# A change to a kernel

A Trainium2 kernel in Tile. Each change is traced through the code before it is run; then its result is given, and at the end why.

## The inputs

From the reference program:

~~~python
D_MODEL = 1024
BATCH = 1
SEQ = 512
DEPTH = 1
SB_HEADS = 8
SB_HEAD_DIM = 64
SB_WIDTH = SB_HEADS * SB_HEAD_DIM
Q_BLOCK = 128
RW_HEADS = 8
RW_HEAD_DIM = 64
RW_WIDTH = RW_HEADS * RW_HEAD_DIM
DECAY_LORA = 64
ICLR_LORA = 64
GATE_LORA = 128
GN_EPS = 64e-5
D_FF = 4 * D_MODEL
PLE_DIM = 256
NORM_EPS = 1e-6
SB_COLS = 3 * SB_WIDTH
RW_COLS = 3 * RW_WIDTH + DECAY_LORA + ICLR_LORA + GATE_LORA
GATE_COLS = 2 * D_MODEL
IN_COLS = SB_COLS + RW_COLS + GATE_COLS
kernel_name = "hybrid_stickbreak_rwkv7_gated_block"
_drawn_inputs = setup_inputs
def setup_inputs(seed: int = 0) -> dict:
    key = jax.random.key(seed)
    ks = jax.random.split(key, 26)
    nrm = lambda k, shape, fan_in: jax.random.normal(k, shape, jnp.float32) * (fan_in ** -0.5)
    gain = lambda k, shape: 1.0 + 0.02 * jax.random.normal(k, shape, jnp.float32)
    L = DEPTH
    return {
        "x": jax.random.normal(ks[0], (BATCH, SEQ, D_MODEL), jnp.float32),
        "p": jax.random.normal(ks[1], (DEPTH, BATCH, SEQ, PLE_DIM), jnp.float32),
        "attn_norm_g": gain(ks[2], (L, D_MODEL)),
        "w_in": nrm(ks[3], (L, D_MODEL, IN_COLS), D_MODEL),
        "shift_mu": jax.random.uniform(ks[4], (L, RW_COLS), jnp.float32, 0.0, 1.0),
        "decay_w0": jax.random.uniform(ks[5], (L, RW_WIDTH), jnp.float32, -3.0, 1.0),
        "decay_w2": 0.5 * nrm(ks[6], (L, DECAY_LORA, RW_WIDTH), DECAY_LORA),
        "iclr_a0": 0.1 * jax.random.normal(ks[7], (L, RW_WIDTH), jnp.float32),
        "iclr_a2": 0.5 * nrm(ks[8], (L, ICLR_LORA, RW_WIDTH), ICLR_LORA),
        "gate_g2": nrm(ks[9], (L, GATE_LORA, RW_WIDTH), GATE_LORA),
        "k_k": 0.85 + 0.02 * jax.random.normal(ks[10], (L, RW_WIDTH), jnp.float32),
        "k_a": gain(ks[11], (L, RW_WIDTH)),
        "r_k": 0.1 * jax.random.normal(ks[12], (L, RW_HEADS, RW_HEAD_DIM), jnp.float32),
        "ln_x_w": gain(ks[13], (L, RW_WIDTH)),
        "ln_x_b": 0.01 * jax.random.normal(ks[14], (L, RW_WIDTH), jnp.float32),
        "w_up_sb": nrm(ks[15], (L, SB_WIDTH, D_MODEL), SB_WIDTH),
        "w_up_rw": nrm(ks[16], (L, RW_WIDTH, D_MODEL), RW_WIDTH),
        "w_out": nrm(ks[17], (L, D_MODEL, D_MODEL), D_MODEL),
        "mlp_norm_g": gain(ks[18], (L, D_MODEL)),
        "w_ff1": nrm(ks[19], (L, D_MODEL, D_FF), D_MODEL),
        "w_ff2": nrm(ks[20], (L, D_FF, D_MODEL), D_FF),
        "ple_norm_g": gain(ks[21], (L, D_MODEL)),
        "w_ple_gate": nrm(ks[22], (L, D_MODEL, D_MODEL), D_MODEL),
        "w_ple_proj": nrm(ks[23], (L, PLE_DIM, D_MODEL), PLE_DIM),
        "final_norm_g": gain(ks[24], (D_MODEL,)),
    }
def setup_inputs(seed=0):
    import zlib
    import numpy as np
    out = dict(_drawn_inputs(seed))
    spreads = {}
    factors = {'attn_norm_g': 4.111,
     'decay_w2': 4.08,
     'iclr_a0': 4.384,
     'k_k': 200.0,
     'k_a': 8.0,
     'ln_x_w': 200.0,
     'ln_x_b': 200.0,
     'mlp_norm_g': 23.814,
     'ple_norm_g': 200.0,
     'final_norm_g': 23.02,
     'p': 16.207,
     'w_ple_gate': 34.358,
     'w_ple_proj': 16.116}
    for name, (base, spread) in spreads.items():
        noise = np.random.default_rng([zlib.crc32(name.encode()), seed]).standard_normal(out[name].shape)
        drawn = base * np.exp(spread * noise) if base else spread * noise
        out[name] = __import__('jax').numpy.asarray(drawn.astype(out[name].dtype))
    for name, factor in factors.items():
        out[name] = (out[name] * factor).astype(out[name].dtype)
    return out
~~~

## The kernel

This version passes the check below. Parts that the changes do not touch are left out, as marked.

~~~python
from contextlib import ExitStack, nullcontext
from itertools import cycle, islice
import numpy as np
import concourse.bass as bass
import concourse.tile as tile
from concourse import mybir
from concourse._compat import with_exitstack
F32 = mybir.dt.float32
F32R = mybir.dt.float32r
BF16 = mybir.dt.bfloat16
AF = mybir.ActivationFunctionType
ALU = mybir.AluOpType
PSUM = bass.MemoryType.PSUM
DRAM = bass.MemoryType.DRAM
P = 128
T = 512
D = 1024
KT = D // P
HP = 4
C = 64
NC = T // C
CP = NC // 2
# ... lines 23 to 27 left out
for _name, _w in (("attn_g", 8), ("mlp_g", 8), ("ple_g", 8), ("final_g", 8), ("mu", 14), ("w0", 4), ("a0", 4),
# ... lines 29 to 32 left out
U_PLE, U_QKV, U_RW, U_GSB, U_GRW, U_UPSB, U_UPRW, U_OUT, U_FF1, U_FF2, U_GATE = range(11)
UNITS = {U_PLE: 2, U_QKV: 12, U_RW: 14, U_GSB: 8, U_GRW: 8, U_UPSB: 4, U_UPRW: 4, U_OUT: 8, U_FF1: 32, U_FF2: 32, U_GATE: 8}
UBASE = {}
_n = 0
for _u, _w in UNITS.items():
    UBASE[_u] = _n
# ... lines 39 to 41 left out
def make_consts():
# ... lines 43 to 47 left out
    parts[K_ONE] = np.full((P, P), 1.0 / D)
# ... lines 49 to 58 left out
    parts[K_CAUS] = np.where(i[:, None] >= i[None, :], -1e30, 0.0)
    off, n = {}, 0
    for k in sorted(parts):
        off[k] = n
        n += parts[k].shape[1]
    return np.ascontiguousarray(np.concatenate([parts[k] for k in sorted(parts)], 1).astype(np.float32)), off
CONSTS, COFF = make_consts()
NCONST = COFF[K_BO]
PADX = 504
PAD = 180
@with_exitstack
def tile_block(ctx: ExitStack, tc: tile.TileContext, xT, xt, pT, wts, lora, cols_d, gfin_d, consts_d, out, dbg=None):
    nc = tc.nc
    act, dve, pool, pe, sync = nc.scalar, nc.vector, nc.gpsimd, nc.tensor, nc.sync
    HALVES = (slice(0, 64), slice(64, 128))
    def r32(ap):
        return ap.bitcast(F32)
# ... lines 76 to 82 stand in the diff
    cst = const.tile([P, NCONST], F32, name="cst")
    cols = const.tile([P, NCOLS], F32, name="cols")
    bones = const.tile([P, P], F32R, name="bones")
    omm = const.tile([P, 14], F32, name="omm")
    const.tile([P, PAD], F32, name="pad")
    lora_w = const.tile([P, 1024], F32, name="lora_w")
    w2a2, g2 = lora_w[:, 0:512], lora_w[:, 512:1024]
    def cc(k, w):
        return cst[:, COFF[k]:COFF[k] + w]
    ident, onesd = cc(K_ID, P), cc(K_ONE, P)
    def col(name, i):
        return cols[:, COLS[name] + i:COLS[name] + i + 1]
    LNEXP = "natural_log_exp_and_others"
    act.preload_act_table_set(LNEXP)
    seq = []
    for hp in range(HP):
        seq += [(U_QKV, hp), (U_QKV, 4 + hp), (U_QKV, 8 + hp)]
    seq += [(U_RW, 12), (U_RW, 13)]
    def mixes(hp):
        return [(U_RW, 4 + hp), (U_RW, hp), (U_RW, 8 + hp)]
    FILL = [mixes(1) + [(U_GSB, 0), (U_GSB, 1)], mixes(2) + [(U_GSB, 2), (U_GSB, 3)], mixes(3) + [(U_GSB, 4), (U_GSB, 5)],
            [(U_GSB, 6), (U_GSB, 7)] + [(U_GRW, m) for m in range(4)],
# ... lines 105 to 116 stand in the diff
    AHEAD = 3
    homes = {}
    sources = {}
    def unit(i):
        return wts[UBASE[seq[i][0]] + seq[i][1]]
    def load_to(n):
# ... lines 123 to 129 stand in the diff
        while state["i"] < min(n, len(seq)):
# ... lines 131 to 137 stand in the diff
                hi = wpool.tile([P, 1024], F32R, name="w_hi")
                lo = wpool.tile([P, 1024], F32R, name="w_lo")
            act.copy(out=hi, in_=raw)
            dve.tensor_tensor(out=lo, in0=raw, in1=r32(hi), op=ALU.subtract)
            ready.setdefault(seq[i], []).append((hi, lo))
    def weights(*u):
        assert seq[state["used"]] == u, (seq[state["used"]], u)
        state["used"] += 1
        fetch_to(state["used"])
        state["due"] = 3
        return ready[u].pop(0)
    def mm3(ps, w, base, rhs, k, first, last, t=slice(0, T)):
        hi, lo = w
        xh, xl = rhs
        wh, wl = hi[:, base + k * P:base + (k + 1) * P], lo[:, base + k * P:base + (k + 1) * P]
        pe.matmul(ps, wh, xh[:, k, t], start=first, stop=False)
        pe.matmul(ps, wh, xl[:, k, t], start=False, stop=False)
        pe.matmul(ps, wl, xh[:, k, t], start=False, stop=last)
        step()
    def step():
        state["due"] -= 1
        if state["due"] == 0:
            fetch_to(state["used"] + AHEAD - 1, 1)
    def rows3(ps, w, rhs, tt, k, first, last, cs=slice(0, 512)):
        xh, xl = (r[:, :, tt * P:(tt + 1) * P] for r in rhs)
        for j in range(2):
            wh, wl = (p_.rearrange("p (j f) -> p j f", j=2)[:, j, cs] for p_ in w)
            pe.matmul(ps, xh[:, k + j], wh, start=first and j == 0, stop=False, skip_group_check=True)
            pe.matmul(ps, xh[:, k + j], wl, start=False, stop=False, skip_group_check=True)
            pe.matmul(ps, xl[:, k + j], wh, start=False, stop=last and j == 1, skip_group_check=True)
            step()
    def product(ps, w, rhs, nk=KT, base=0, t=slice(0, T)):
        for k in range(nk):
            mm3(ps, w, base, rhs, k, k == 0, k == nk - 1, t)
    def product_steps(ps, w, rhs):
        for k in range(KT):
            mm3(ps, w, 0, rhs, k, k == 0, k == KT - 1)
            yield
    def split(hi, lo, src):
        act.copy(out=hi, in_=src)
        dve.tensor_tensor(out=lo, in0=src, in1=r32(hi), op=ALU.subtract)
    def sum_squares(pool_, src, k, ssum):
# ... lines 180 to 182 left out
        sq = pool_.tile([P, T], F32, name="sq", bufs=2)[:, 0:src.shape[-1]]
        act.activation(out=sq, in_=src, func=AF.Square)
        if k == 1:
            dve.scalar_tensor_tensor(out=ssum, in0=sq, scalar=NORM_EPS * D / P, in1=ssum, op0=ALU.add, op1=ALU.add)
        else:
            dve.tensor_tensor(out=ssum, in0=ssum, in1=sq, op=ALU.add)
    def root(r, n, v):
        vi, ri = v.bitcast(mybir.dt.int32), r.bitcast(mybir.dt.int32)
        dve.tensor_scalar(out=ri, in0=vi, scalar1=1, scalar2=None, op0=ALU.logical_shift_right)
        dve.tensor_scalar(out=ri, in0=ri, scalar1=-1.0, scalar2=float(0x5f3759df), op0=ALU.mult, op1=ALU.add)
        for _ in range(3):
            dve.tensor_tensor(out=n, in0=r, in1=r, op=ALU.mult)
            dve.scalar_tensor_tensor(out=n, in0=n, scalar=-0.5, in1=v, op0=ALU.mult, op1=ALU.mult)
            dve.scalar_tensor_tensor(out=r, in0=n, scalar=1.5, in1=r, op0=ALU.add, op1=ALU.mult)
    def rsqrt(r, nt, src):
# ... lines 198 to 201 left out
        dve.scalar_tensor_tensor(out=r, in0=nt, scalar=1.5, in1=r, op0=ALU.add, op1=ALU.mult)
        return square
    def rstd_of(pool_, ps, ssum, r=None):
        n = ssum.shape[-1]
        pe.matmul(ps, onesd, ssum, start=True, stop=True)
        if r is None:
            r = pool_.tile([P, T], F32, name="rstd", bufs=2)[:, 0:n]
        nt = pool_.tile([P, T], F32, name="nt", bufs=1)[:, 0:n]
        state["square"] = rsqrt(r, nt, ps)
# ... lines 211 to 215 left out
    pa = sP.enter_context(tc.tile_pool(name="pa", bufs=1))
    psm = ctx.enter_context(tc.tile_pool(name="psm", bufs=2, space=PSUM))
    with ExitStack() as sA:
        h_hi = pa.tile([P, KT, T], F32R, name="h_hi")
        h_lo = pa.tile([P, KT, T], F32R, name="h_lo")
        h = (h_hi, h_lo)
        rs = pa.tile([P, T], F32, name="rs")
        def drive(*parts):
            parts = [list(p_) for p_ in parts]
            todo = [[n, g_, 0] for n, g_ in parts if n]
            while todo:
                t = min(todo, key=lambda x: (x[2] + 0.5) / x[0])
                t[2] += 1
                if next(t[1], "end") == "end":
                    todo.remove(t)
        t12 = pa.tile([P, T], F32, name="t12")
        t13 = pa.tile([P, T], F32, name="t13")
        def mixed(i, dst):
            w = weights(U_RW, i)
            ps = psm.tile([P, T], F32, name="ps_m")
            yield from product_steps(ps, w, h)
            u = pa.tile([P, T], F32, name="u", tag="gg", bufs=2)
            dve.tensor_tensor(out=u, in0=ps, in1=rs, op=ALU.mult)
            act.activation(out=dst, in_=u, func=AF.Copy, scale=omm[:, i:i + 1])
            dve.scalar_tensor_tensor(out=dst[:, 1:T], in0=u[:, 0:T - 1], scalar=col("mu", i),
                                     in1=dst[:, 1:T], op0=ALU.mult, op1=ALU.add)
        mix = {}
        def mixed_unit(i):
            mix[i] = pa.tile([P, T], F32, name="mix", bufs=4)
# ... lines 245 to 250 left out
        with ExitStack() as s1:
            p1 = s1.enter_context(tc.tile_pool(name="p1", bufs=2))
# ... lines 253 to 255 left out
            ZB = [0, 512, 1024, 896]
# ... lines 257 to 261 left out
            for _ in range(12):
# ... lines 263 to 265 left out
            raws = [wpool.tile([P, 1024], F32, name="w_raw", bufs=2) for _ in range(2)]
            first_w = [[wpool.tile([P, 1024], F32R, name=n) for n in ("w_hi", "w_lo")] for _ in range(2)]
            xs_in = {}
            def first_weights(i, part):
                cs = slice(part * 512, part * 512 + 512)
                sync.dma_start(out=raws[i][:, cs], in_=unit(i)[:, cs])
                split(first_w[i][0][:, cs], first_w[i][1][:, cs], raws[i][:, cs])
            def first_x(k):
# ... lines 274 to 277 left out
                dve.scalar_tensor_tensor(out=h_lo[:, k, :], in0=xs_in[k][1], scalar=col("attn_g", k), in1=r32(h_hi[:, k, :]),
                                         op0=ALU.mult, op1=ALU.subtract)
# ... lines 280 to 286 left out
            for k in range(4, KT):
                first_x(k)
            loaded.extend(raws)
            state["i"] = 2
            for i in range(2):
                ready[seq[i]] = [tuple(first_w[i])]
            fetch_to(3)
            for k in range(KT):
                sum_squares(p1, xs_in[k][1], k, ssum)
            sync.dma_start(out=cst, in_=consts_d[:, 0:NCONST])
            first = p1.tile([P, 4 * P], F32, name="first", tag="sums", bufs=1)
            sync.dma_start(out=first, in_=consts_d[:, NCONST:NCONST + 4 * P])
            tri, neg = (p1.tile([P, P], F32R, name=n, bufs=1) for n in ("tri", "neg"))
            ident_b, caus_b = (p1.tile([P, P], BF16, name=n, bufs=1) for n in ("ident_b", "caus_b"))
            def c1(k):
                return first[:, COFF[k] - NCONST:COFF[k] - NCONST + P]
# ... lines 303 to 307 left out
            def projected(hp, i, ps):
                if i == 0:
# ... lines 310 to 313 left out
                    for hh, (sl, ot) in enumerate((HALVES, HALVES[::-1])):
                        act.copy(out=qq[hh][sl], in_=t[sl])
                        pool.tensor_copy(out=qq[hh][ot], in_=t[sl])
                        dve.tensor_tensor(out=ql[hh][sl], in0=t[sl], in1=r32(qq[hh][sl]), op=ALU.subtract)
                    heads[hp] = [qq, ql]
                elif i == 1:
                    t = p1.tile([P, T], F32, name="kT", tag="qkv", bufs=3)
                    dve.tensor_tensor(out=t, in0=ps, in1=rs, op=ALU.mult)
                    kk = [p1.tile([P, T], F32R, name=f"kk{hh}") for hh in range(2)]
                    for hh, (sl, ot) in enumerate((HALVES, HALVES[::-1])):
                        act.copy(out=kk[hh][sl], in_=t[sl])
                        dve.tensor_tensor(out=kk[hh][ot], in0=t[sl], in1=r32(kk[hh][sl]), op=ALU.subtract)
                    heads[hp].append(kk)
# ... lines 327 to 330 left out
            def token_major(hp, t):
                ps = psm.tile([P, T], F32, name="ps_m")
# ... lines 333 to 335 left out
                ps4 = ps.rearrange("p (j h d) -> p j h d", j=4, h=2)
                act.copy(out=vv[:, :, :, 0, :], in_=ps4)
                dve.tensor_tensor(out=vv[:, :, :, 1, :], in0=ps4, in1=r32(vv[:, :, :, 0, :]), op=ALU.subtract)
                heads[hp] += [vv, p1.tile([P, T], F32, name="oo", bufs=1)]
            def projections(hp, which=range(3)):
                for i in which:
                    w = weights(U_QKV, i * 4 + hp)
                    ps = psm.tile([P, T], F32, name="ps_m") if (hp, i) > (1, 0) else ps_z()
# ... lines 344 to 346 left out
            def z(zt, j, lo=0, n=None):
                b = 0 if j == 0 else (2 if j == 2 else 1)
                s = ZB[j] - BANKS[b][0] + lo
                n = ZN[j] - lo if n is None else n
                return zt[b][:, s:s + n]
            def scores(hp, hh, got):
                qq, ql, kk = heads[hp][:3]
# ... lines 354 to 358 left out
                for b, js in BLOCKS:
                    zt[b] = ps_z()
                    for j in js:
                        s = slice(j * P, (j + 1) * P)
                        pe.matmul(z(zt, j), kk[hh][:, s], qq[hh][:, j * P:T], start=j < 3, stop=False, skip_group_check=True)
                        pe.matmul(z(zt, j), kk[hh][:, s], ql[hh][:, j * P:T], start=False, stop=False, skip_group_check=True)
# ... lines 365 to 370 left out
                    dve.scalar_tensor_tensor(out=e, in0=zt[b][:, :n], scalar=0.0, in1=e, op0=ALU.max, op1=ALU.add)
                    split(sph[:, s:s + n], spl[:, s:s + n], e)
                    if b == 1:
                        sums = p1.tile([P, 512], F32, name="sums", bufs=1)
                        hi, lo = (p1.tile([P, 640], F32R, name=name) for name in ("sums_hi", "sums_lo"))
                        for to, i in ((0, 2), (256, 1)):
                            for part, d in ((sph, hi), (spl, lo)):
                                pool.tensor_copy(out=d[:, to:to + P], in_=part[:, ZB[i]:ZB[i] + P])
                        dve.tensor_tensor(out=sums[:, 0:P], in0=sp[:, ZB[2] + P:ZB[2] + 2 * P], in1=sp[:, ZB[3]:ZB[3] + P], op=ALU.add)
                        split(hi[:, P:2 * P], lo[:, P:2 * P], sums[:, 0:P])
                        for c, other in ((0, sp[:, ZB[2]:ZB[2] + P]), (P, sums[:, 0:P])):
                            dve.tensor_tensor(out=sums[:, 256 + c:384 + c], in0=sp[:, ZB[1] + P + c:ZB[1] + 2 * P + c], in1=other, op=ALU.add)
                        pool.tensor_copy(out=hi[:, 384:640], in_=sums[:, 256:512])
                        pool.tensor_tensor(out=lo[:, 384:640], in0=sums[:, 256:512], in1=r32(hi[:, 384:640]), op=ALU.subtract)
                        got["later"] = hi, lo
                    yield
            def attend(hp, hh, got):
# ... lines 388 to 393 left out
                def output(js):
                    for j in js:
                        for part in (wh, wl):
                            pe.matmul(ps_o[:, j * P:T], vv[:, j, hh, :, :].rearrange("p a d -> p (a d)"),
                                      part[:, ZB[j]:ZB[j] + ZN[j]], start=j == 2 and part is wh, stop=j == 0 and part is wl,
                                      skip_group_check=True)
                before = ()
                for b, js in BLOCKS:
                    s, n = BANKS[b]
                    for part in (sph, spl):
                        pe.matmul(zt[b][:, :n], tri, part[:, s:s + n], start=False, stop=False, skip_group_check=True)
                    j = js[0]
                    for part, later in zip((sph, spl), got["later"]):
                        after = (later[:, 256:640], later[:, 0:256], part[:, ZB[3]:ZB[3] + P])[j]
# ... lines 408 to 413 left out
                    before = js
# ... lines 415 to 423 left out
            pss = [psm.tile([P, T], F32, name="ps_m") for _ in range(2)]
# ... lines 425 to 443 left out
            def early():
                for hp in range(1, HP):
                    yield from projections(hp)
                yield from early_mixes()
# ... lines 448 to 467 left out
        with ExitStack() as s2:
            p2 = s2.enter_context(tc.tile_pool(name="p2", bufs=1))
# ... lines 470 to 473 left out
            with tc.issue_after(state["exp"].ins):
                load = act.preload_act_table_set("sigmoid_and_others")
# ... lines 476 to 486 left out
            NBIG, NMID = 9, 3
# ... lines 488 to 525 left out
            def fill(u, i):
# ... lines 527 to 530 left out
                if u == U_UPSB:
# ... lines 532 to 539 left out
                    for m in range(2):
                        ga = tmp()
# ... lines 542 to 551 left out
                ps = psm.tile([P, T], F32, name="ps_m")
# ... lines 553 to 561 left out
            def prepare(hp, got):
# ... lines 563 to 567 left out
                with tc.issue_after(state["load"].ins):
# ... lines 569 to 572 left out
                with tc.issue_after(state["load"].ins):
# ... lines 574 to 582 left out
                state["norm"] = rsqrt(rr, sq, rn)
# ... lines 584 to 602 left out
                dve.scalar_tensor_tensor(out=ke, in0=ke, scalar=1.0, in1=k_, op0=ALU.add, op1=ALU.mult)
# ... lines 604 to 637 left out
                for g in range(2):
                    yield
                    pss = [ps_gen() for _ in range(2)]
                    for c in range(4):
                        cp, q = g * 2 + c // 2, c % 2
                        for hh, sl in enumerate(HALVES):
                            pe.matmul(pss[hh][:, c * P:(c + 1) * P], BK[sl, 2 * cp + 1 - q, :, :].rearrange("p s t -> p (s t)"),
                                      Q[sl, cp, 1 + 2 * q:3 + 2 * q, :], start=True, stop=True)
                    for hh in range(2):
                        ps4 = pss[hh].rearrange("p (cp s t) -> p cp s t", cp=2, s=4)
                        pk = slice(hh * 4 + 2 * g, hh * 4 + 2 * g + 2)
                        dve.tensor_tensor(out=LM[:, pk], in0=ps4[:, :, 1:3, :],
                                          in1=strict.rearrange("p (o u t) -> p o u t", o=1, u=1).broadcast_to([P, 2, 2, C]),
                                          op=ALU.mult)
                        dve.tensor_tensor(out=DE[:, hh, g * 4:g * 4 + 4, :].rearrange("p (cp q) t -> p cp q t", q=2),
                                          in0=ps4[:, :, 0::3, :],
# ... lines 654 to 673 left out
                for r, rows in enumerate(QUADS):
# ... lines 675 to 677 left out
                dve.tensor_reduce(out=L8, in_=own8.rearrange("p k (b i) -> p k i b", b=4), axis=mybir.AxisListType.X, op=ALU.add)
# ... lines 679 to 686 left out
                for r, rows in enumerate(QUADS):
                    dve.transpose(out=N[rows], in_=LM[rows, :, r // 2, r % 2 * 32:r % 2 * 32 + 32])
                dve.tensor_tensor(out=N, in0=N, in1=o8.broadcast_to([P, 8, 32]), op=ALU.mult)
                for i in range(7):
# ... lines 691 to 693 left out
                    dve.tensor_tensor(out=Xt[:, :, i + 1:8], in0=Xt[:, :, i + 1:8], in1=t, op=ALU.add)
# ... lines 695 to 697 left out
                for r, rows in enumerate(QUADS):
# ... lines 699 to 708 left out
                dve.tensor_tensor(out=X, in0=ps[:, :, 0], in1=X, op=ALU.add)
                yield
                ps = times(slice(0, 1))
                dve.tensor_tensor(out=X, in0=ps[:, :, 0], in1=X, op=ALU.add)
# ... lines 713 to 732 left out
                for cp in range(CP):
                    for hh in range(2):
                        j = cp * 2 + hh
                        for q, (own, oth) in enumerate((HALVES, HALVES[::-1])):
# ... lines 737 to 741 left out
                W = p2.tile([P, CP, 2, C], F32, name="W", tag="mid", bufs=NMID)
                for g in range(2):
# ... lines 744 to 748 left out
                    ps4 = ps.rearrange("p (c h x) -> p c h x", c=2, h=2)
                    act.copy(out=W[:, g * 2:g * 2 + 2], in_=ps4[:, :, :, C:P])
                    act.copy(out=UV0[:, g * 2:g * 2 + 2], in_=ps4[:, :, :, 0:C])
                yield
                ps = ps_gen()
                for cp in range(CP):
                    pe.transpose(out=ps[:, cp * P:(cp + 1) * P], in_=W[:, cp].rearrange("p h x -> p (h x)"), identity=ident)
                act.copy(out=Q[:, :, 0::5, :], in_=ct(ps))
                got.update(Q=Q, DE=DE, UV=UV, UV0=UV0, BKt=BKt, gc_=gc_, bon=bon)
            def scan(hp, got):
# ... lines 759 to 761 left out
                S = None
                for c in range(NC):
                    yield
                    cp, q = c // 2, 1 - c % 2
                    half, oth = HALVES[q], HALVES[1 - q]
                    psu = ps_chain()
                    if S is None:
                        pool.tensor_copy(out=UV[half, cp, q, :], in_=UV0[half, cp, :, :].rearrange("p h x -> p (h x)"))
                    else:
                        pe.matmul(psu[:, 0:P], Q[:, cp, 4 * q:4 * q + 2, :].rearrange("p s t -> p (s t)"), S, start=True, stop=True)
                        dve.tensor_tensor(out=UV[half, cp, q, :], in0=psu[half, 0:P],
                                          in1=UV0[half, cp, :, :].rearrange("p h x -> p (h x)"), op=ALU.add)
                    if c < NC - 1:
# ... lines 775 to 780 left out
                        if S is None:
                            for sl in HALVES:
                                dve.tensor_scalar(out=Sn[sl, sl], in0=ps[sl, 0:C], scalar1=gc[sl], scalar2=None, op0=ALU.mult)
                        else:
                            Sg = p2.tile([P, C], F32, name="Sg", bufs=4)
                            for sl in HALVES:
                                pool.tensor_scalar(out=Sg[sl], in0=S[sl, sl], scalar1=gc[sl], scalar2=None, op0=ALU.mult)
                                dve.scalar_tensor_tensor(out=Sn[sl, sl], in0=ps[sl, 0:C], scalar=gc[sl], in1=Sg[sl],
                                                         op0=ALU.mult, op1=ALU.add)
                    for hh in range(2):
                        sl = HALVES[hh]
                        pe.matmul(psu[oth, sl], DE[:, hh, 2 * cp + q, :], UV[:, cp, q, sl], start=S is None, stop=True, skip_group_check=True)
                    act.copy(out=y[oth, cp, :], in_=psu[oth, 0:P])
                    if c < NC - 1:
                        S = Sn
# ... lines 796 to 800 left out
                dve.tensor_reduce(out=st[:, 0, :], in_=y3, axis=mybir.AxisListType.X, op=ALU.add)
                dve.scalar_tensor_tensor(out=y3, in0=each(0), scalar=-1.0 / C, in1=y3, op0=ALU.mult, op1=ALU.add)
                sq = p2.tile([P, CP, P], F32, name="sq2", tag="gn", bufs=2)
                act.activation(out=sq, in_=y, func=AF.Square)
                dve.tensor_reduce(out=st[:, 1, :], in_=sq.rearrange("p c (h x) -> p (c h) x", h=2), axis=mybir.AxisListType.X, op=ALU.add)
                dve.tensor_scalar(out=st[:, 1, :], in0=st[:, 1, :], scalar1=1.0 / C, scalar2=GN_EPS, op0=ALU.mult, op1=ALU.add)
# ... lines 807 to 814 left out
                dve.tensor_tensor(out=yf, in0=yf, in1=bon, op=ALU.add)
                ps = ps_chain()
                pe.matmul(ps, g2[:, csl], t13, start=True, stop=True)
                dve.tensor_tensor(out=o_rw[:, hp, :], in0=yf, in1=ps, op=ALU.mult)
                if orw:
                    split(orw[0][:, hp, :], orw[1][:, hp, :], o_rw[:, hp, :])
            def filling(units):
                for u in units:
                    yield from fill(*u)
            got = [{} for _ in range(HP)]
            for st in range(HP + 1):
                parts = [(len(FILL[st]) * KT, filling(FILL[st]))]
                if st < HP:
                    parts.append((28, prepare(st, got[st])))
                if st > 0:
                    parts.append((11, scan(st - 1, got[st - 1])))
                drive(*parts)
# ... lines 832 to 838 stand in the diff
    COLHALF = (slice(0, 512), slice(512, D))
    ps4 = ctx.enter_context(tc.tile_pool(name="ps4", bufs=6, space=PSUM))
# ... lines 841 to 851 stand in the diff
        for kp in range(KT // 2):
            ps = ps_main().rearrange("p (j t) -> p j t", j=2)
            for j in range(2):
                for t in range(2):
                    k = kp * 2 + j
                    pe.transpose(out=ps[:, j, t * P:(t + 1) * P], in_=xs[:, half * 2 + t, k * P:(k + 1) * P], identity=ident)
            for j in range(2):
                k = kp * 2 + j
                t2 = slice(half * 256, half * 256 + 256)
                act.activation(out=hx[0][:, k, t2], in_=ps[:, j], func=AF.Copy, scale=col(gname, k))
                dve.scalar_tensor_tensor(out=hx[1][:, k, t2], in0=ps[:, j], scalar=col(gname, k), in1=r32(hx[0][:, k, t2]),
                                         op0=ALU.mult, op1=ALU.subtract)
    def embeddings(tts, w, dst):
        for tt in tts:
            ps = ps_main()
            rows3(ps, w, pin, tt, 0, True, True)
            act.copy(out=dst(tt), in_=ps)
    def norm_of(pool_, name):
        st = pool_.tile([P, 3, TT], F32, name=name)
        sq = pool_.tile([P, D], F32, name="sqj", tag="T2a")
        for tt in range(TT):
            act.activation(out=sq, in_=xs[:, tt, :], func=AF.Square, accum_out=st[:, 0, tt:tt + 1])
# ... lines 874 to 890 stand in the diff
                act.activation(out=gb, in_=gb, func=AF.Sigmoid)
            if m % 2 == 0:
                w = weights(U_UPRW, m // 2)
            ps = ps_main()
# ... lines 895 to 927 stand in the diff
        for tt in range(TT):
            dg = p4.tile([P, P], F32, name="dg", bufs=2)
# ... lines 930 to 939 stand in the diff
            r = lower[m] = p4.tile([P, T], F32, name="rk", bufs=4)
        else:
            r = p4.tile([P, T], F32, name="r")
        dve.scalar_tensor_tensor(out=r, in0=ps, scalar=0.0, in1=rs2, op0=ALU.max, op1=ALU.mult)
        act.activation(out=r, in_=r, func=AF.Square)
        sums = const.tile([P, 4, HT], F32, name="sums", tag="lora_w")
        lo_, hi_ = r[:, 0:HT], r[:, HT:T]
        if m < 4:
            split(fA11[0][:, m], fA11[1][:, m], lo_)
# ... lines 949 to 1002 stand in the diff
            if qd == 0 and m < 2:
                continue
            if qd == 0 and m == 2:
                spread()
# ... lines 1007 to 1039 stand in the diff
    r4 = p4.tile([P, 3, TT], F32, name="r4")
    def gated(ps, tt, cs, i):
        n = ps.shape[-1]
        t = p4.tile([P, T], F32, name="t4", bufs=3)[:, 0:n]
        s_ = act.activation(out=t, in_=ps, func=AF.Sigmoid, scale=r3[:, tt:tt + 1])
        dve.tensor_tensor(out=t, in0=t, in1=ple[:, tt, cs], op=ALU.mult)
        dve.tensor_tensor(out=xs[:, tt, cs], in0=xs[:, tt, cs], in1=t, op=ALU.add)
        sq = p4.tile([P, T], F32, name="sq4", bufs=2)[:, 0:n]
        if i == 2:
            with tc.issue_after(s_.ins):
                act.preload_act_table_set(LNEXP)
            return s_, dve.scalar_tensor_tensor(out=sq, in0=xs[:, tt, cs], scalar=1.0, in1=xs[:, tt, cs], op0=ALU.mult, op1=ALU.mult,
                                                accum_out=s4[:, tt, i:i + 1])
        else:
            act.activation(out=sq, in_=xs[:, tt, cs], func=AF.Square, accum_out=s4[:, tt, i:i + 1])
    def finished(tt, after=None):
        v, r, n = (r4[:, i, tt:tt + 1] for i in range(3))
        dve.tensor_reduce(out=v, in_=s4[:, tt, :], axis=mybir.AxisListType.X, op=ALU.add)
        dve.tensor_scalar(out=v, in0=v, scalar1=1.0 / D, scalar2=NORM_EPS, op0=ALU.mult, op1=ALU.add)
        (root if tt < TT - 1 else rsqrt)(r, n, v)
        with tc.issue_after(after[0].ins) if after else nullcontext():
            act.activation(out=xg[tt], in_=xg[tt], func=AF.Copy, scale=r)
        sync.dma_start(out=out[:, tt, COLHALF[0]], in_=xg[tt])
        o = p4.tile([P, T], F32, name="o", bufs=3)
        with tc.issue_after(after[1].ins) if after else nullcontext():
# ... lines 1065 to 1071 stand in the diff
        dve.tensor_tensor(out=xg[tt], in0=xs[:, tt, COLHALF[0]], in1=gfin[:, COLHALF[0]], op=ALU.mult)
    ws = [weights(U_GATE, 4 + kk) for kk in range(4)]
    for tt in range(TT):
        parts = (slice(0, 512),) if tt < TT - 1 else (slice(0, 256), slice(256, 512))
        for i, cs in enumerate(parts):
            ps = ps_main()
            for kk in range(4):
                rows3(ps[:, cs], ws[kk], hx, tt, kk * 2, kk == 0, kk == 3, cs)
            last = gated(ps[:, cs], tt, slice(512 + cs.start, 512 + cs.stop), 1 + i)
        if tt > 0:
            finished(tt - 1, last)
    finished(TT - 1)
def layout(i):
    a = {k: np.asarray(v) for k, v in i.items()}
    def feat(x):
        return np.ascontiguousarray(x.T.reshape(-1, P, T).transpose(1, 0, 2))
    def units(w):
        k, m = w.shape
# ... lines 1090 to 1099 left out
    parts = {
        U_PLE: rows(a["w_ple_proj"][0]),
# ... lines 1102 to 1107 left out
        U_OUT: rows(a["w_out"][0]),
        U_FF1: units(a["w_ff1"][0]),
        U_FF2: np.concatenate([rows(ff2[q * 1024:(q + 1) * 1024]) for q in range(4)], 0),
        U_GATE: rows(a["w_ple_gate"][0]),
    }
    wts = np.ascontiguousarray(np.concatenate([parts[u] for u in UNITS], 0))
    lora = np.ascontiguousarray(np.concatenate(
        [np.concatenate([a["decay_w2"][0], a["iclr_a2"][0]], 0), a["gate_g2"][0]], 1))
    vecs = {"attn_g": a["attn_norm_g"], "mlp_g": a["mlp_norm_g"], "ple_g": a["ple_norm_g"], "final_g": a["final_norm_g"],
# ... lines 1117 to 1119 left out
    return {"in_xT_dram": feat(a["x"][0]), "in_xt_dram": np.ascontiguousarray(a["x"][0].reshape(-1, P, D).transpose(1, 0, 2)),
            "in_pT_dram": feat(a["p"][0, 0]), "in_wts_dram": wts, "in_lora_dram": lora,
            "in_cols_dram": cols, "in_gfin_dram": np.ascontiguousarray(np.broadcast_to(a["final_norm_g"], (P, D))),
            "in_consts_dram": CONSTS}
def kernel(**inputs):
# ... lines 1125 to 1129 left out
    args.append(nc.dram_tensor("out_0_dram", (P, T // P, D), F32, kind="ExternalOutput").ap())
# ... lines 1131 to 1134 left out
    return np.ascontiguousarray(got.transpose(1, 0, 2)).reshape(1, T, D)
~~~

## The check

Each version is built for the chip and then run in the instruction-level simulator with its race detector on. The run must end, and the outputs must be finite and agree with the reference within bounds. A version can fail by a data race, a semaphore race, a deadlock, NaN or inf, wrong values, a read of memory that it has not written, or a refusal by the build. The simulator fills memory that was never written with NaN and refuses most reads of bytes that still belong to an earlier tile. Tile gives a tile its slot at its first write; tiles of one tag take their slots in the order in which the code first writes them, while other ready work may be reordered; a deadlock over slots is found when the kernel is built.

## Change 1, to the kernel above

~~~diff
--- before.py
+++ after.py
@@ -76,7 +76,7 @@
     const = ctx.enter_context(tc.tile_pool(name="const", bufs=1))
     wpool = ctx.enter_context(tc.tile_pool(name="wpool", bufs=3))
     dpool = ctx.enter_context(tc.tile_pool(name="dpool", bufs=1, space=DRAM))
-    ple_d = dpool.tile([P, T // P, 512], F32, name="ple_d")
+    ple_d = dpool.tile([P, T // P, D], F32, name="ple_d")
     o_sb = dpool.tile([P, HP, T], F32, name="o_sb")
     gates = dpool.tile([P, 2 * KT, T], F32, name="gates")
     upsb = dpool.tile([P, KT, T], F32, name="upsb")
@@ -105,12 +105,13 @@
             [(U_GRW, m) for m in range(4, 8)] + [(U_UPSB, m) for m in range(4)]]
     seq += mixes(0) + sum(FILL, [])
     seq += [(U_UPRW, m) for m in range(4)]
-    seq += [(U_OUT, m) for m in range(8)]
-    seq += [(U_PLE, 0)]
+    def sevenths(u, qd, which=range(7)):
+        return [(u, qd, i, p_) for i in which for p_ in range(2)]
+    seq += sevenths(U_OUT, 0, (0, 1)) + [(U_PLE, 0)] + sevenths(U_OUT, 0, range(2, 7))
+    seq += [(U_PLE, 1)]
     for qd in range(4):
         seq += [(U_FF1, qd * 8 + m) for m in range(8)]
-        seq += [(U_FF2, qd, i, p_) for i in range(7) for p_ in range(2)]
-    seq += [(U_PLE, 1)]
+        seq += sevenths(U_FF2, qd)
     seq += [(U_GATE, m) for m in range(8)]
     ready, loaded = {}, []
     state = {"i": 0, "used": 0, "due": 0}
@@ -123,7 +124,7 @@
         while len(loaded) < min(n, len(seq)):
             i = len(loaded)
             loaded.append(None)
-            if seq[i][0] != U_FF2:
+            if seq[i] not in sources:
                 loaded[i] = wpool.tile([P, 1024], F32, name="w_raw", bufs=2)
                 sync.dma_start(out=loaded[i], in_=unit(i))
     def fetch_to(n, ahead=0):
@@ -131,7 +132,7 @@
             i = state["i"]
             state["i"] += 1
             load_to(i + 1 + ahead)
-            raw = loaded[i] if seq[i][0] != U_FF2 else sources[seq[i]]()
+            raw = sources[seq[i]]() if seq[i] in sources else loaded[i]
             if seq[i] in homes:
                 hi, lo = homes[seq[i]]()
             else:
@@ -832,7 +833,7 @@
     px = ctx.enter_context(tc.tile_pool(name="px", bufs=1, side="right"))
     TT = T // P
     xs = px.tile([P, TT, D], F32, name="xs")
-    hx = [px.tile([P, KT, T], F32R, name=f"hx{i}") for i in range(2)]
+    outS = [px.tile([P, 4, 4, T // 2], F32R, name=f"outS{i}", tag=f"hx{i}") for i in range(2)]
     px.tile([P, PADX], F32, name="padx")
     pins = pr.tile([P, 2, 2, T], F32R, name="pins", tag="o_rw")
     pin = [pins[:, i] for i in range(2)]
@@ -841,11 +842,13 @@
     banks = cycle((psm, psm) + (ps4,) * 6)
     def ps_main():
         return next(banks).tile([P, T], F32, name="ps_m")
-    def by_token(u, i, rhs, half):
+    def by_token(u, rhs, between):
         pss = [ps_main() for _ in range(TT)]
         for kk in range(4):
-            w = weights(u, i + half * 4 + kk)
+            w = weights(u, kk)
             for tt in range(TT):
+                if (kk, tt) == (0, 2):
+                    between()
                 rows3(pss[tt], w, rhs, tt, kk * 2, kk == 0, kk == 3)
         return pss
     def gained(gname, half):
@@ -874,17 +877,95 @@
         dve.tensor_scalar(out=st[:, 0, :], in0=st[:, 0, :], scalar1=1.0 / D, scalar2=NORM_EPS, op0=ALU.mult, op1=ALU.add)
         root(st[:, 1, :], st[:, 2, :], st[:, 0, :])
         return st[:, 1, :]
+    HT = T // 2
+    def minus(out, a, b):
+        dve.tensor_tensor(out=out, in0=a, in1=b, op=ALU.subtract)
+    def plus(out, a, b):
+        dve.tensor_tensor(out=out, in0=a, in1=b, op=ALU.add)
+    def part(two, j):
+        return [t[:, :, j] for t in two]
+    def by_halves(r, sums, low, A2, S, k):
+        lo_, hi_ = r[:, 0:HT], r[:, HT:T]
+        split(A2[0][:, k], A2[1][:, k], r.rearrange("p (j t) -> p j t", j=2))
+        plus(sums[:, 1], low[:, HT:T], hi_)
+        minus(sums[:, 2], sums[:, 1], low[:, 0:HT])
+        minus(sums[:, 3], lo_, sums[:, 2])
+        split(S[0][:, k], S[1][:, k], sums[:, 1:4])
+    class Seven:
+        RIGHT = ("B11", "B21", "T2", "B11", "B12", "B22", "B21")
+        BLOCK = {"B11": 0, "B21": 2, "B12": 4, "B22": 6}
+        def __init__(self, u, qd, home, left, early):
+            self.at, self.home, self.left, self.blocks = (u, qd), home, left, {}
+            before = {4: (self.T1, 0), 5: (self.T1, 1), 7: (self.T4, 0), 8: (self.T4, 1)}
+            if not early:
+                before = {4: (self.early, 0), 5: (self.early, 1), 6: (self.T1, 0), 7: (self.T1, 1), 8: (self.T4, 0), 9: (self.T4, 1)}
+            def source(i, p_):
+                f, a = before.get(2 * i + p_, (lambda a: None, 0))
+                f(a)
+                return self.blocks[self.RIGHT[i], p_]
+            for i in range(7):
+                for p_ in range(2):
+                    sources[(u, qd, i, p_)] = lambda i=i, p_=p_: source(i, p_)
+        def load(self, n, p_):
+            t = self.blocks[n, p_] = self.home(n, p_)
+            u, qd = self.at
+            sync.dma_start(out=t, in_=wts[UBASE[u] + qd * 8 + self.BLOCK[n] + p_])
+        def early(self, p_):
+            b = self.blocks
+            minus(b["B12", p_], b["B22", p_], b["B12", p_])
+            b["T2", p_] = self.home("T2", p_)
+            plus(b["T2", p_], b["B12", p_], b["B11", p_])
+        def T1(self, p_):
+            b = self.blocks
+            minus(b["B11", p_], b["B22", p_], b["T2", p_])
+        def T4(self, p_):
+            b = self.blocks
+            minus(b["B21", p_], b["B21", p_], b["T2", p_])
+        def product(self, i, pss, between=None):
+            op = self.left[i]
+            first = pss is None
+            pss = pss or [ps_main() for _ in range(2)]
+            for p_ in range(2):
+                w = weights(*self.at, i, p_)
+                for t2 in range(2):
+                    rows3(pss[t2], w, op, t2, p_ * 2, first and p_ == 0, p_ == 1)
+                if p_ == 0 and between:
+                    between()
+            return pss
+        def to_x(self, pss, th, half):
+            for t2 in range(2):
+                xb = xs[:, th * 2 + t2, COLHALF[half]]
+                dve.tensor_tensor(out=xb, in0=pss[t2], in1=xb, op=ALU.add)
+        def run(self, after=None, between=None):
+            V = self.product(0, None)
+            self.to_x(V, 0, 0)
+            self.to_x(self.product(1, None), 0, 0)
+            if after:
+                after()
+            V = self.product(2, V)
+            self.to_x(V, 0, 1)
+            W = self.product(3, None)
+            self.to_x(W, 1, 1)
+            V = self.product(4, V)
+            self.to_x(V, 1, 1)
+            W = self.product(5, W)
+            self.to_x(W, 0, 1)
+            V = self.product(6, V, between)
+            self.to_x(V, 1, 0)
     with ExitStack() as s3:
         p3 = s3.enter_context(tc.tile_pool(name="p3", bufs=1))
-        mg = [pa.tile([P, KT, T], F32R, name="mg0", tag="h_lo"), p3.tile([P, KT, T], F32R, name="mg1")]
-        for tt in range(TT):
-            sync.dma_start(out=xs[:, tt, :], in_=xt[:, tt, :])
-        praw = p3.tile([P, 2, T], F32, name="praw")
-        sync.dma_start(out=praw, in_=pT)
+        mA2_ = pa.tile([P, 2, 4, 2, HT], F32R, name="mA2", tag="h_lo")
+        mA2 = [mA2_[:, i] for i in range(2)]
+        mS3 = [p3.tile([P, 4, HT], F32R, name=f"mS3{i}") for i in range(2)]
+        mA11, mS1, mS2, mS4 = (part(outS, j) for j in range(4))
+        wout = Seven(U_OUT, 0, lambda n, p_: (wpool.tile([P, 1024], F32, name="w_raw", bufs=2) if n == "T2" else
+                                              p3.tile([P, 1024], F32, name=f"{n}{'ab'[p_]}")),
+                     (mA11, part(mA2, 0), mS2, mS1, mS3, mS4, part(mA2, 1)), False)
+        low = {}
         for m in range(8):
             early = {0: ("mix", "mix"), 1: ("mix", "mix"), 2: ("gg", "gg")}.get(m)
             ga, gb = (pa.tile([P, T], F32, name=n, tag=early[j], bufs=4 if early[j] == "mix" else 2) if early else
-                      p3.tile([P, T], F32, name=n, bufs=3) for j, n in enumerate(("ga", "gb")))
+                      p3.tile([P, T], F32, name=n, bufs=(5, 3)[j]) for j, n in enumerate(("ga", "gb")))
             sync.dma_start(out=ga, in_=upsb[:, m, :])
             sync.dma_start(out=gb, in_=gates[:, KT + m, :])
             with tc.issue_after(state["norm"].ins):
@@ -895,33 +976,47 @@
             product(ps, w, orw, nk=4, base=m % 2 * 512)
             dve.tensor_tensor(out=gb, in0=ps, in1=gb, op=ALU.mult)
             dve.tensor_tensor(out=ga, in0=ga, in1=gb, op=ALU.add)
-            split(mg[0][:, m, :], mg[1][:, m, :], ga)
-        split(pin[0], pin[1], praw)
-        for half in range(2):
-            pss = by_token(U_OUT, 0, mg, half)
+            if m < 4:
+                low[m] = ga
+                split(mA11[0][:, m], mA11[1][:, m], ga[:, 0:HT])
+                for n, p_ in ((("B11", 0), ("B11", 1)), (("B21", 0), ("B21", 1)), (("B12", 0), ("B22", 0)), (("B12", 1), ("B22", 1)))[m]:
+                    wout.load(n, p_)
+            else:
+                by_halves(ga, const.tile([P, 4, HT], F32, name="sums", tag="lora_w"), low[m - 4], mA2, outS_ := [t[:, :, 1:4] for t in outS], m - 4)
+                sync.dma_start(out=xs[:, m - 4, :], in_=xt[:, m - 4, :])
+        for k in range(2):
+            praw = p3.tile([P, T], F32, name="gb", bufs=3)
+            sync.dma_start(out=praw, in_=pT[:, k, :])
+            split(pin[0][:, k, :], pin[1][:, k, :], praw)
+        def kept(tt, half, pool_, tag, n):
+            t = pool_.tile([P, 512], F32, name="pl", tag=tag, bufs=n)
+            embeddings((tt,), state["ple"], lambda tt: t)
+            sync.dma_start(out=ple_d[:, tt, COLHALF[half]], in_=t)
+        def after():
+            sums = const.tile([P, 4, HT], F32, name="sums", tag="lora_w")
+            for k in range(4):
+                minus(sums[:, k], low[k][:, 0:HT], low[k][:, HT:T])
+            split(mS3[0], mS3[1], sums)
+            state["ple"] = weights(U_PLE, 0)
             for tt in range(TT):
-                dve.tensor_tensor(out=xs[:, tt, COLHALF[half]], in0=pss[tt], in1=xs[:, tt, COLHALF[half]], op=ALU.add)
+                kept(tt, 0, p3, "gb", 3)
+        def turn():
+            hx.extend(px.tile([P, KT, T], F32R, name=f"hx{i}") for i in range(2))
+            gained("mlp_g", 0)
+        hx = []
+        wout.run(after, turn)
     sP.close()
     sM = ctx.enter_context(ExitStack())
     p4 = sM.enter_context(tc.tile_pool(name="p4", bufs=1))
-    HT = T // 2
     fA11, fS3 = ([p4.tile([P, 4, HT], F32R, name=f"{n}{i}") for i in range(2)] for n in ("fA11", "fS3"))
     fA2 = [p4.tile([P, 4, 2, HT], F32R, name=f"fA2{i}") for i in range(2)]
     fS = [p4.tile([P, 4, 3, HT], F32R, name=f"fS{i}") for i in range(2)]
-    def part(two, j):
-        return [t[:, :, j] for t in two]
     LEFT = (fA11, part(fA2, 0), part(fS, 1), part(fS, 0), fS3, part(fS, 2), part(fA2, 1))
     rs2 = p4.tile([P, T], F32, name="rs2")
-    w = weights(U_PLE, 0)
-    def kept(tt):
-        t = p4.tile([P, 512], F32, name="pl", tag="rk", bufs=4)
-        return t
-    for half in range(2):
-        for tt in (half * 2, half * 2 + 1):
-            t = kept(tt)
-            embeddings((tt,), w, lambda tt: t)
-            sync.dma_start(out=ple_d[:, tt, :], in_=t)
-        gained("mlp_g", half)
+    state["ple"] = weights(U_PLE, 1)
+    for tt in range(TT):
+        kept(tt, 1, p4, "rk", 4)
+    gained("mlp_g", 1)
     r2 = norm_of(p4, "st2")
     def spread():
         ps = ps_main()
@@ -930,10 +1025,6 @@
             dve.tensor_scalar(out=dg, in0=ident, scalar1=r2[:, tt:tt + 1], scalar2=float(D), op0=ALU.mult, op1=ALU.mult)
             pe.matmul(ps[:, tt * P:(tt + 1) * P], onesd, dg, start=True, stop=True)
         act.copy(out=rs2, in_=ps)
-    def minus(out, a, b):
-        dve.tensor_tensor(out=out, in0=a, in1=b, op=ALU.subtract)
-    def plus(out, a, b):
-        dve.tensor_tensor(out=out, in0=a, in1=b, op=ALU.add)
     lower = {}
     def squared(ps, m):
         if m < 4:
@@ -949,54 +1040,15 @@
             minus(sums[:, 0], lo_, hi_)
             split(fS3[0][:, m], fS3[1][:, m], sums[:, 0])
         else:
-            k, low = m - 4, lower[m - 4]
-            split(fA2[0][:, k], fA2[1][:, k], r.rearrange("p (j t) -> p j t", j=2))
-            plus(sums[:, 1], low[:, HT:T], hi_)
-            minus(sums[:, 2], sums[:, 1], low[:, 0:HT])
-            minus(sums[:, 3], lo_, sums[:, 2])
-            split(fS[0][:, k], fS[1][:, k], sums[:, 1:4])
-    blocks = {}
-    def load_block(qd, n, p_):
-        i = {"B11": 0, "B21": 2, "B12": 4, "B22": 6}[n] + p_
-        t = blocks[n, p_] = p4.tile([P, 1024], F32, name=f"{n}{'ab'[p_]}")
-        sync.dma_start(out=t, in_=wts[UBASE[U_FF2] + qd * 8 + i])
-    def sums_early(p_):
-        minus(blocks["B12", p_], blocks["B22", p_], blocks["B12", p_])
-        blocks["T2", p_] = p4.tile([P, 1024], F32, name=f"T2{'ab'[p_]}")
-        plus(blocks["T2", p_], blocks["B12", p_], blocks["B11", p_])
-    def T1(p_):
-        minus(blocks["B11", p_], blocks["B22", p_], blocks["T2", p_])
-    def T4(p_):
-        minus(blocks["B21", p_], blocks["B21", p_], blocks["T2", p_])
-    RIGHT = ("B11", "B21", "T2", "B11", "B12", "B22", "B21")
-    BEFORE = {4: lambda: T1(0), 5: lambda: T1(1), 7: lambda: T4(0), 8: lambda: T4(1)}
-    for qd in range(4):
-        for i in range(7):
-            for p_ in range(2):
-                def source(i=i, p_=p_):
-                    BEFORE.get(2 * i + p_, lambda: None)()
-                    return blocks[RIGHT[i], p_]
-                sources[U_FF2, qd, i, p_] = source
+            by_halves(r, sums, lower[m - 4], fA2, fS, m - 4)
+    quarters = [Seven(U_FF2, qd, lambda n, p_: p4.tile([P, 1024], F32, name=f"{n}{'ab'[p_]}"), LEFT, True) for qd in range(4)]
     LOADS = [[("B12", 0), ("B22", 0)], [("B11", 0), ("B12", 1)], [("B22", 1), ("B11", 1)], [("B21", 0), ("B21", 1)]]
-    def seventh(qd, i, pss):
-        op = LEFT[i]
-        first, last = pss is None, True
-        pss = pss or [ps_main() for _ in range(2)]
-        for p_ in range(2):
-            w = weights(U_FF2, qd, i, p_)
-            for t2 in range(2):
-                rows3(pss[t2], w, op, t2, p_ * 2, first and p_ == 0, p_ == 1)
-        return pss
-    def to_x(pss, th, half):
-        for t2 in range(2):
-            xb = xs[:, th * 2 + t2, COLHALF[half]]
-            dve.tensor_tensor(out=xb, in0=pss[t2], in1=xb, op=ALU.add)
     for qd in range(4):
         waiting = []
         for m in range(8):
             w = weights(U_FF1, qd * 8 + m)
             for l in LOADS[m] if m < 4 else ():
-                load_block(qd, l[0], l[1])
+                quarters[qd].load(*l)
             ps = ps_main()
             product(ps, w, hx)
             waiting.append((ps, m))
@@ -1007,33 +1059,17 @@
             while waiting:
                 squared(*waiting.pop(0))
             if m in (2, 4):
-                sums_early(m // 2 - 1)
-        V = seventh(qd, 0, None)
-        to_x(V, 0, 0)
-        to_x(seventh(qd, 1, None), 0, 0)
-        V = seventh(qd, 2, V)
-        to_x(V, 0, 1)
-        W = seventh(qd, 3, None)
-        to_x(W, 1, 1)
-        V = seventh(qd, 4, V)
-        to_x(V, 1, 1)
-        W = seventh(qd, 5, W)
-        to_x(W, 0, 1)
-        V = seventh(qd, 6, V)
-        to_x(V, 1, 0)
+                quarters[qd].early(m // 2 - 1)
+        quarters[qd].run(between=(lambda: gained("ple_g", 0)) if qd == 3 else None)
     sM.close()
     p4 = ctx.enter_context(tc.tile_pool(name="p5", bufs=1))
     wg = [p4.tile([P, 4, 1024], F32R, name=f"wg{i}") for i in range(2)]
     for kk in range(4):
         homes[(U_GATE, 4 + kk)] = lambda kk=kk: [t[:, kk, :] for t in wg]
     ple = p4.tile([P, TT, D], F32, name="ple")
-    sync.dma_start(out=ple[:, :, COLHALF[0]], in_=ple_d)
+    sync.dma_start(out=ple, in_=ple_d)
     gfin = p4.tile([P, D], F32, name="gfin")
     sync.dma_start(out=gfin, in_=gfin_d)
-    w = weights(U_PLE, 1)
-    for half in range(2):
-        gained("ple_g", half)
-        embeddings((half * 2, half * 2 + 1), w, lambda tt: ple[:, tt, COLHALF[1]])
     r3 = norm_of(p4, "st3")
     s4 = p4.tile([P, TT, 4], F32, name="s4")
     dve.memset(s4, 0.0)
@@ -1065,7 +1101,7 @@
             dve.scalar_tensor_tensor(out=o, in0=xs[:, tt, COLHALF[1]], scalar=r, in1=gfin[:, COLHALF[1]], op0=ALU.mult, op1=ALU.mult)
         sync.dma_start(out=out[:, tt, COLHALF[1]], in_=o)
     xg = []
-    pss = by_token(U_GATE, 0, hx, 0)
+    pss = by_token(U_GATE, hx, lambda: gained("ple_g", 1))
     for tt in range(TT):
         gated(pss[tt], tt, COLHALF[0], 0)
         xg.append(p4.tile([P, T], F32, name="xg", bufs=TT))
~~~

### Trace

1. The hunks, in order.
 - `ple_d` widens to D columns in DRAM.
 - `seq`: U_OUT becomes 14 "sevenths" with `(U_PLE, 0)` between products 1 and 2; `(U_PLE, 1)` moves ahead of U_FF1.
 - `load_to` and `fetch_to`: the test becomes membership in `sources`.
 - `px`: `outS` under tags hx0 and hx1 replaces the early `hx`.
 - `by_token` loses its half and gains `between`.
 - Class `Seven`, `by_halves`, `part`, `minus` and `plus` are hoisted. The s3 block is rewritten: `mA2`, `mS3`, blocks in p3, T2 under tag w_raw, `ga` with bufs 5, `praw` and `pl` under tag gb, `after`, `turn`, `wout.run`.
 - p4: `kept(tt, 1, ...)`, then `gained("mlp_g", 1)`.
 - FF2 uses `quarters`; quarter 3 calls `gained` inside product 6.
 - p5: `ple` is loaded whole, and `gained("ple_g", 1)` moves into `by_token`.

2. Weight order. Let b be the index of `(U_UPRW, 0)`. OUT (0,0) is b+4, (1,1) is b+7, PLE 0 is b+8, (2,0) is b+9, (6,1) is b+18, PLE 1 is b+19 and FF1 starts at b+20. `run` uses products 0 and 1, then `after` takes `weights(U_PLE, 0)`, then products 2 to 6; PLE 1 follows. The assert in `weights` holds.

3. Are `sources` filled before `load_to` reaches U_OUT? Fetching runs to `used + AHEAD - 1` and loading one further, so before s3 loads end at b+2. `wout` is built before the m loop, so b+4 is registered in time. FF2 starts at b+28, and `quarters` is built at about b+20. This closes.

4. Are blocks loaded before `source` reads them? (0,0) is fetched during m=4 and B11 loads at m=0. B21 loads at m=1, B12 and B22 at m=2 and 3. (2,0) is fetched during product 1, after all of them. `self.early(0)` writes T2 before T1 at key 6 and T4 at key 8. B11 is overwritten by T1 only after (0,*) was split; B21 likewise, after (1,*).

5. Does T2 under w_raw (two slots) block? First writes run UPRW 3, PLE 0, T2a, T2b, PLE 1. PLE 0 is split at b+8, before T2b at b+10. PLE 1 loads while b+18 is fetched, after T4(1) at b+14. No cycle here.

6. Algebra and shapes. `outS` is [P,4,4,256]: index 0 is A11, and 1 to 3 take `sums[:, 1:4]`. The left tuple is A11, A2(0), S2, S1, S3, S4, A2(1), the same order as `LEFT`. `BLOCK` gives units 0,1 / 2,3 / 4,5 / 6,7, which fits the old `half * 4 + kk` indexing. The expression `outS_ := [...]` is a legal positional argument. `low[0..3]` stay alive: m=0,1 fill four mix slots, m=2 the two gg slots, and m=3..7 fit `ga` bufs 5.

7. `turn` creates `hx` over `outS`. The last reader of `outS` is product 5 (S4); product 6 reads `mA2`. `gained("mlp_g", 0)` reads tokens 0 to 255 of `xs`, whose blocks (0,0) and (0,1) are finished by `to_x(W, 0, 1)`. Closed.

8. PSUM slots. `banks = cycle((psm, psm) + (ps4,) * 6)`; psm has 2 bufs and ps4 has 6, which together are all 8 banks in the Trainium skill's PSUM page. Do tiles held across `run` keep a later one from its slot? The calls of `ps_main` are counted from 0:
 - The m loop makes one call per m, calls 0 to 7. Nothing before it calls `ps_main`.
 - `V = self.product(0, None)` makes calls 8 and 9. 8 mod 8 = 0 and 9 mod 8 = 1, so both are psm.
 - `self.product(1, None)` makes calls 10 and 11, ps4.
 - `after()` runs `kept(tt, 0, p3, "gb", 3)` for four tt, each with one `ps_main` in `embeddings`: calls 12 to 15, ps4.
 - `V = self.product(2, V)` makes no call.
 - `W = self.product(3, None)` makes calls 16 and 17: 16 mod 8 = 0 and 17 mod 8 = 1, both psm.

9. Are the psm slots free when W is first written? V0 and V1 occupy both. V is still written by `self.product(4, V)` and `self.product(6, V, between)` and last read by `self.to_x(V, 1, 0)`. Neither slot is released before that read, so W's first matmul must wait for the end of product 6.

10. Could reordering let products 4 to 6 run first? `self.to_x(W, 1, 1)` and then `self.to_x(V, 1, 1)` both read and write `xs[:, 2:4, COLHALF[1]]`, so V's add follows W's. Product 6 writes V after that add has read it. So product 6 needs W's add, W's add needs W's matmuls, and those need V's release after product 6. The weight tiles say the same: w_hi and w_lo have 3 slots, so fetch b+14 reuses the slot of b+11, which product 3 reads. The cycle does not depend on schedule.

11. Does the same happen in FF2? There W is taken 4 calls after V, with no `after`, so W never falls on both psm slots while V holds them. The old U_OUT held four independent tiles per half. The four calls inside `after` are what move W to distance 8.

12. Remaining PSUM places. `turn` makes calls 18 to 21, all ps4. From 22: kept 22 to 25, gained 26 to 29, and quarter 0 takes 15 with `spread`. Quarters 1 and 2 take 14 each, so quarter 3 starts at 73 and its V is 81 and 82: one in psm, one in ps4. Its `gained` at 87 to 90 finds one psm slot free. `by_token` with `between` uses 4 + 4 tiles, which fit. These close.

13. Space: p3 drops mg1 (16 KiB) and a 4 KiB praw and gains 8 KiB of mS3, 32 KiB of blocks and 4 KiB of `ga`, a net gain of about 24 KiB in a region that p2 used earlier. Sizes that the total needs are in lines left out, so it cannot be formed and is not decisive.

14. Ranking. Step 9's cycle is certain on every schedule: both psm slots belong to V while W, needed before V can finish, asks for the same pool. Data order, shapes, weight order and DRAM use trace clean. An unseen space refusal is only possible. The forecast is a slot deadlock, found while the kernel is built.

Verdict before the run: it deadlocks (chance of passing: 6 in 100).

### Result

The version deadlocked.

~~~text
DeadlockException: Deadlock detected!
Tile ps_m_4734 (needed by I-4736, InstMatmult from kernel.py::166) is waiting for a slot of tag 'ps_m' (without tag= or offset=, a tile's tag is its name) of pool 'psm' (bufs=2); all of that tag's slots are held by ps_m_4567, ps_m_4568.
Tile hx0_4860 (needed by I-4867, InstActivation from kernel.py::864) is waiting for a slot of tag 'hx0' (without tag= or offset=, a tile's tag is its name) of pool 'px' (bufs=1); all of that tag's slots are held by outS0_4308.
Tile w_raw_4907 (needed by I-4908, InstDMACopy from kernel.py::129) is waiting for a slot of tag 'w_raw' (without tag= or offset=, a tile's tag is its name) of pool 'wpool' (bufs=2); all of that tag's slots are held by w_raw_4831, w_raw_4851.
Tile w_hi_4797 (needed by I-4799, InstTensorCopy from kernel.py::141) is waiting for a slot of tag 'w_hi' (without tag= or offset=, a tile's tag is its name) of pool 'wpool' (bufs=3); all of that tag's slots are held by w_hi_4708, w_hi_4725, w_hi_4781.
If the tiles on a line above must be live at the same time, raise bufs= for their tag or give some of them another tag.
  line 1167, in kernel: with tile.TileContext(nc) as tc:
~~~

## Trying a fix

Steps 8 to 10 found it: ps_m_4567 and ps_m_4568 are V, and ps_m_4734 is W's first tile. The hx0, w_raw and w_hi lines follow from it. W must come from ps4; advancing banks twice after the four kept calls supplies that.

~~~diff
--- before.py
+++ after.py
@@ -1001,4 +1001,6 @@
             for tt in range(TT):
                 kept(tt, 0, p3, "gb", 3)
+            for _ in range(2):
+                next(banks)
         def turn():
             hx.extend(px.tile([P, KT, T], F32R, name=f"hx{i}") for i in range(2))
~~~

W now takes positions 18 and 19 and the calls in turn take 20 to 23, all ps4, while V alone holds psm. Later positions move by two: quarter 3 has V at 83 and 84, W at 87 and 88, gained at 89 to 92, and by_token starts at 93. None needs a slot whose holder waits on it. An SBUF overflow, or a numeric fault behind the deadlock, remains the main risk. Chance of passing: 83 in 100.

The patched version passed the check.

The pass confirms that W on ps4 ends the deadlock and that the larger p3 fits. The patch cures the fault, keeps the whole change, and gives up two places of one turn. In the cause, "W must come from ps4" is too strong: W needs two slots that V does not hold, so if V were taken from ps4, W could stay on psm. The patched version was not run on a chip.

## Why change 1 failed

By the description of the check, a tile takes its slot at its first write; by the message, it waits while all slots of its tag in that pool are held. A free slot in ps4 is no help to a tile taken from psm. Before the change, each half of U_OUT filled four tiles, none of which needed another's result to be finished and read, so a wrap of `banks` only had to wait.

On a chip. The build stops while the instructions are being ordered, so no program exists and nothing reaches a chip.

The trace in hindsight. The forecast was right. Steps 8 to 10 decided it, and the counts in step 12 hold for the failing version. One remark in step 10 is false, that fetch b+14 reuses the slot of b+11; the cycle does not rest on it. Counted in code order around `ps_m_4734`, the held `w_hi` tiles 4708 and 4725 are likely product 3's (b+11 and b+12), 4781 is (5,0) and the waiting 4797 is (5,1). The tiles of b+13 and b+14 had then already been given slots and released, so product 4's matmuls ran ahead of W, and the cycle closes through the adds on `xs` and product 6.

Step 13 rested on left-out lines. The patch leaves SBUF allocation untouched, and the patched version passed, which settles the space doubt. The pass also bears out the data order, shapes and weight order of steps 2 to 7.

To carry over. When a change inserts tile requests between two accumulators drawn from a rotation of PSUM pools, count the calls between them modulo the rotation: if the second lands on a pool whose slots are all held by the first, and the first cannot release one before the second's result is used, the build deadlocks.
